# A change to a kernel

A Trainium2 kernel in raw Bass. Each change is traced through the code before it is run; then its result is given, and at the end why.

## The inputs

From the reference program:

~~~python
D_MODEL = 1024
BATCH = 1
SEQ = 512
DEPTH = 2
GRID_W = 64
EPS = 1e-6
A_HEADS = 8
A_KV_HEADS = 2
A_HEAD_DIM = 64
A_GROUP = A_HEADS // A_KV_HEADS
A_BLOCK = 128
ROPE_THETA = 10000.0
ROPE_FREQS = A_HEAD_DIM // 4
DN_HEADS = 8
DN_DK = 64
DN_DV = 64
DN_CONV_W = 5
DN_CHUNK = 64
D_FF = 2816
FFN_CONV_W = 3
N_BRANCH = 2
A_Q = A_HEADS * A_HEAD_DIM
A_KV = A_KV_HEADS * A_HEAD_DIM
DN_QK = DN_HEADS * DN_DK
DN_V = DN_HEADS * DN_DV
SPLIT_SIZES = (A_Q, A_KV, A_KV, DN_QK, DN_QK, DN_V, 2 * DN_HEADS, 2 * DN_HEADS, DN_V, N_BRANCH * D_MODEL)
N_IN = A_Q + 2 * A_KV + 2 * DN_QK + 2 * DN_V + 4 * DN_HEADS + N_BRANCH * D_MODEL
N_MEM = 256
HEAD_DIM = 128
RET_HEADS = D_MODEL // (2 * HEAD_DIM)
RET_DK = HEAD_DIM
RET_DV = HEAD_DIM
RET_CHUNK = 128
ROPE_BASE = 10000.0
HG_HEADS = D_MODEL // (2 * HEAD_DIM)
HG_DK = HEAD_DIM
HG_DV = HEAD_DIM
HG_CHUNK = 64
F_FLOOR = 1e-6
DSA_HEADS = D_MODEL // HEAD_DIM
DSA_HD = HEAD_DIM
DSA_BRANCHES = ((128, 1), (512, 4), (2048, 16))
def setup_inputs(seed=0):
    out = dict(first_inputs(seed))
    for name, value in second_inputs(seed + 1).items():
        if name != "x":
            out[name + "_2"] = value
    return out
def setup_inputs(seed=0):
    import zlib
    import numpy as np
    out = dict(_drawn_inputs(seed))
    spreads = {}
    factors = {'q_norm_g': 8.0,
     'k_norm_g': 8.0,
     'ev_ret_norm_g_2': 7.442,
     'ev_hg_norm_g_2': 7.356,
     'od_q_norm_g_2': 8.0,
     'od_k_norm_g_2': 8.0,
     'xa_norm_g_2': 8.0,
     'xa_mem_norm_g_2': 8.0,
     'xa_q_norm_g_2': 8.0,
     'xa_k_norm_g_2': 8.0,
     'ffn_conv_b_2': 8.0}
    for name, (base, spread) in spreads.items():
        noise = np.random.default_rng([zlib.crc32(name.encode()), seed]).standard_normal(out[name].shape)
        drawn = base * np.exp(spread * noise) if base else spread * noise
        out[name] = jnp.asarray(drawn.astype(out[name].dtype))
    for name, factor in factors.items():
        out[name] = (out[name] * factor).astype(out[name].dtype)
    return out
~~~

## The kernel

This version passes the check below. Parts that the changes do not touch are left out, as marked.

~~~python
from contextlib import ExitStack, contextmanager
import numpy as np
import concourse.bass as bass
from concourse import mybir
P = 128
D_MODEL, SEQ, DEPTH = 1024, 512, 2
KB = D_MODEL // P
NCH = SEQ // P
EPS = 1e-6
A_HEADS, A_KV, A_HD = 8, 2, 64
DN_HEADS, DN_D, DN_CONV_W = 8, 64, 5
D_FF = 2816
# ... lines 13 to 43 left out
def build(nc, w_k8, w_k12, w_k10, xT, memT, par, cst, even, odd, outT, scratch, stop=None, dump=None):
    F, R = mybir.dt.float32, mybir.dt.float32r
    ALU, ACT, AX = mybir.AluOpType, mybir.ActivationFunctionType, mybir.AxisListType
    MUL, ADD, SUB = ALU.mult, ALU.add, ALU.subtract
    ctx = ExitStack()
    with ctx:
        def sb(name, shape, dtype=F):
# ... lines 51 to 54 left out
        def sem(name):
            return ctx.enter_context(nc.semaphore(name))
        X = sb("X", [P, KB * SEQ])
        H_LO, = views(("H_LO", KB * SEQ))
        H = sb("H", [P, KB * SEQ])
        W_LO = views(*((f"W_LO{s}", SLAB_TILES * P) for s in range(SLOTS)))
        SLAB = [sb(f"SLAB{s}", [P, SLAB_TILES * P]) for s in range(SLOTS)]
        ACT_HI, ACT_LO, H_LO2, H_HI = views(("ACT_HI", 12 * SEQ), ("ACT_LO", 12 * SEQ), ("H_LO2", KB * SEQ),
                                            ("H_HI", KB * SEQ))
        ARENA = sb("ARENA", [P, 40 * SEQ])
        CONST = sb("CONST", [P, CST_N])
        PARAM = sb("PARAM", [P, PAR_N])
        SQ = sb("SQ", [P, 2 * SEQ])
        RT = sb("RT", [P, 2 * SEQ])
        QF, KF, VF = sb("QF", [P, SEQ]), sb("KF", [P, SEQ]), sb("VF", [P, SEQ])
        KTOK, VTOK = sb("KTOK", [P, SEQ]), sb("VTOK", [P, SEQ])
        W_HI = views(*((f"W_HI{s}", SLAB_TILES * P) for s in range(SLOTS)))
        WORK = sb("WORK", [P, 7168])
        GROW = sb("GROW", [16, SEQ])
        GTOK = sb("GTOK", [P, NCH * 48])
        COLS = sb("COLS", [P, 5 * 64])
        PC = sb("PC", [P, 5 * 16])
        STAT = sb("STAT", [P, 64])
        PSUM = ctx.enter_context(nc.psum_tensor("PSUM", [P, 8 * SEQ], F))
        BANK = [PSUM[:, b * SEQ:(b + 1) * SEQ] for b in range(8)]
        def A(i, n=SEQ):
            return ARENA[:, bass.ds(i * SEQ, n)]
        def blk(t, i, n=SEQ, w=SEQ):
            return t[:, bass.ds(i * w, n)]
        def C(name, j=0, n=None):
            a, w = CST[name]
            return CONST[:, a + j * P:a + j * P + (n or P)]
        def eps_col(m):
            return CONST[:, CST["eps"][0] + EPS_MULT.index(m):CST["eps"][0] + EPS_MULT.index(m) + 1]
        def G(name, j=0, w=1):
            return PARAM[:, bass.ds(j * 1 + PAR[name][0], w)]
        def tiles(ap, n):
            return ap.rearrange("p (n c) -> p n c", n=n)
        def spread(ap, n):
            return ap.unsqueeze(2).broadcast_to([ap.shape[0], ap.shape[1], n])
        def each(ap, n):
            return ap.unsqueeze(1).broadcast_to([ap.shape[0], n, ap.shape[1]])
        mm = nc.tensor.matmul
        par_in, x_in, mem_in, even_in, odd_in = (sem(n) for n in ("par_in", "x_in", "mem_in", "even_in", "odd_in"))
        slab_in = [sem(f"slab_in{s}") for s in range(SLOTS)]
        slab_split = [sem(f"slab_split{s}") for s in range(SLOTS)]
        h_hi, h_split = sem("h_hi"), sem("h_split")
        bank_full = [sem(f"bank_full{b}") for b in range(4)]
        bank_free = [sem(f"bank_free{b}") for b in range(4)]
        h_ready, out_done = sem("h_ready"), sem("out_done")
        sq_done, ss_done, rt_done = sem("sq_done"), sem("ss_done"), sem("rt_done")
        dve_step, act_step, pool_step = sem("dve_step"), sem("act_step"), sem("pool_step")
        tap_done, conv_done, silu_done, act_ready = (sem(n) for n in ("tap_done", "conv_done", "silu_done", "act_ready"))
        normed, rot_done, qk_ready, v_ready = sem("normed"), sem("rot_done"), sem("qk_ready"), sem("v_ready")
        tok_psum, tok_ready = sem("tok_psum"), sem("tok_ready")
# ... lines 110 to 115 stand in the diff
            "xt_psum", "tt", "ks", "r", "vn", "vz", "su", "s", "o", "oback", "osum", "y", "zero", "kd")}
        ev = {n: sem("ev_" + n) for n in (
            "lb", "lbe", "sc", "scm", "kv", "state", "o", "osum", "mean", "cen", "y", "f", "lnf", "cum", "diff", "e", "qk",
            "kl", "kd", "cumx", "xi")}
        od = {n: sem("od_" + n) for n in ("row", "row_psum", "rowc", "rows_out", "band_in", "band_used")}
        block = ctx.enter_context(nc.Block())
        class Need:
            def __init__(self):
                self.seen, self.turn, self.per = {}, None, {}
            def __call__(self, s, n=1):
                k = s.name
                self.seen[k] = self.seen.get(k, 0) + n
                if self.turn is None:
                    return self.seen[k]
                if k not in self.per:
                    raise AssertionError(f"{k} is not counted in this loop")
                return self.turn * self.per[k] + self.seen[k]
            skip = __call__
            @contextmanager
            def loop(self, eng, count, per):
                self.per = {s.name: n for s, n in per.items()}
                start = {k: self.seen.get(k, 0) for k in self.per}
                with eng.Fori(0, count) as i:
                    self.turn = i
                    yield i
                    self.turn = None
                moved = {k: self.seen.get(k, 0) - start[k] for k in self.per}
                assert moved == self.per, (moved, self.per)
                for k, n in self.per.items():
                    self.seen[k] = start[k] + n * count
                self.per = {}
        taken = {}
        def banks_taken(eng, need, stage):
            for b in range(4):
                eng.wait_ge(bank_free[b], taken[stage][b])
                need.seen[bank_free[b].name] = taken[stage][b]
        need_sp, need_pe, need_act, need_dve, need_pool = (Need() for _ in range(5))
        slot_free = [None] * SLOTS
        def gemm_sp(sp, src, first, slabs, width, halves=False):
            turns, rest = slabs // SLOTS, slabs % SLOTS
            bank = [2 * (s % 2) + 1 if halves else s for s in range(SLOTS)]
            per = 2 if halves else 1
            before = [need_sp.seen.get(bank_full[bank[s]].name, 0) + (s // 2 if halves else 0) for s in range(SLOTS)]
            def load(s, i):
                sp.dma_start(SLAB[s][:, 0:width * P],
                             src[bass.ds(i * SLOTS + (first + s), 1)].rearrange("o p n -> (o p) n")).then_inc(slab_in[s], 16)
            for s in range(SLOTS):
                if slot_free[s] is not None:
                    sp.wait_ge(*slot_free[s])
                load(s, 0)
            with sp.Fori(1, turns) as i:
                for s in range(SLOTS):
                    sp.wait_ge(bank_full[bank[s]], i * per + (before[s] + 1 - per))
                    load(s, i)
            for s in range(rest):
                sp.wait_ge(bank_full[bank[s]], before[s] + turns)
                load(s, turns)
            for s in range(SLOTS):
                slot_free[s] = (bank_full[bank[s]], before[s] + 1 + (turns - 1 + (s < rest)) * per)
            for b in range(4):
                need_sp.skip(bank_full[b], turns * per + (b < rest))
        def split_weights(pool, slabs, width=KB):
            need = need_pool
            def turn(count):
                for s in range(count):
                    raw, hi, lo = (t[s][:, 0:width * P] for t in (SLAB, W_HI, W_LO))
                    value = pool.to_reg(need(slab_in[s], 16))
                    apart(pool)
                    pool.wait_ge(slab_in[s], value)
                    nc.gpsimd.tensor_scalar(hi, raw, 1.0, 0.0, MUL, ADD).then_inc(pool_step, 1)
                    pool.wait_ge(pool_step, need(pool_step))
                    nc.gpsimd.tensor_tensor(lo, raw, hi.bitcast(F), SUB).then_inc(slab_split[s], 1)
            with need.loop(pool, slabs // SLOTS, {slab_in[s]: 16 for s in range(SLOTS)} | {pool_step: SLOTS}):
                turn(SLOTS)
            turn(slabs % SLOTS)
        def whole_slabs(slabs):
            for s in range(SLOTS):
                need_pool.skip(slab_in[s], 16 * (slabs // SLOTS))
        def gemm_pe(pe, slabs, rhs, kb=KB, n=SEQ, halves=False, ready=None, after=None):
            need = need_pe
            exact = isinstance(rhs, tuple)
            base = need.seen.get(ready.name, 0) if ready is not None else 0
            def turn(count, after=None):
                for s in range(count):
                    if exact:
                        pe.wait_ge(slab_split[s], need(slab_split[s]))
                        need.skip(slab_in[s], 16)
                    else:
                        pe.wait_ge(slab_in[s], need(slab_in[s], 16))
                    b = 2 * (s % 2)
                    for b, k0, k1 in ((b, 0, kb // 2), (b + 1, kb // 2, kb)) if halves else ((s, 0, kb),):
                        pe.wait_ge(bank_free[b], need(bank_free[b]))
                        out = BANK[b][:, 0:n]
                        for k in range(k0, k1):
                            w, w_hi, w_lo = (t[s][:, k * P:(k + 1) * P] for t in (SLAB, W_HI, W_LO))
                            if s == 0 and ready is not None:
                                pe.wait_ge(ready, base + k + 1)
                            if exact:
                                mm(out, w_hi, rhs[0](k), start=k == k0, stop=False)
                                mm(out, w_hi, rhs[1](k), start=False, stop=False)
                                last = mm(out, w_lo, rhs[0](k), start=False, stop=k == k1 - 1)
                            else:
                                last = mm(out, w, rhs(k), start=k == k0, stop=k == k1 - 1)
                        last.then_inc(bank_full[b], 1)
                    if after is not None:
                        after(s)
            per = {bank_free[b]: 2 if halves else 1 for b in range(4)} | {slab_in[s]: 16 for s in range(SLOTS)} | \
                ({slab_split[s]: 1 for s in range(SLOTS)} if exact else {})
            whole = slabs // SLOTS - (after is not None)
            if whole == 1:
                turn(SLOTS)
            elif whole:
                with need.loop(pe, whole, per):
                    turn(SLOTS)
            turn(SLOTS if after is not None else slabs % SLOTS, after)
            if ready is not None:
                need.skip(ready, kb)
# ... lines 233 to 236 left out
        def h_block(k):
            return blk(H, k)
# ... lines 239 to 244 left out
        def skip_banks(need, turns, banks=(0, 1, 2, 3), n=1):
            for b in banks:
                need.skip(bank_full[b], turns * n)
        def copy_out_act(act, turns, first, func=ACT.Copy, n=SEQ, last=4):
            need = need_act
            with need.loop(act, turns, {bank_full[b]: 1 for b in range(4)}) as i:
                for b in range(4):
                    value = act.to_reg(need(bank_full[b]))
                    apart(act)
                    act.wait_ge(bank_full[b], value)
                    nc.scalar.activation(A(i * 4 + (first + b), n), BANK[b][:, 0:n], func
                                         ).then_inc(bank_free[b], 1)
        def add_to_x_dve(dve, turns=range(KB // 4)):
            need = need_dve
            for i in turns:
                for b in range(4):
                    dve.wait_ge(bank_full[b], need(bank_full[b]))
                    xb = blk(X, i * 4 + b)
# ... lines 263 to 281 left out
        def squares_late(k):
            return A(12 + k)
        def h_hi_act(k, hi=H_HI):
            nc.scalar.activation(blk(hi, k), blk(H, k), ACT.Copy).then_inc(h_hi, 1)
# ... lines 286 to 297 left out
        def h_lo_dve(dve, k, lo, hi=H_HI):
            dve.wait_ge(h_hi, need_dve(h_hi))
            nc.vector.tensor_tensor(blk(lo, k), blk(H, k), blk(hi, k).bitcast(F), SUB).then_inc(h_split, 1)
# ... lines 301 to 316 left out
        def norms_act(act, *specs):
            need = need_act
            for c in specs:
                n = c["n"]
                def turn(i, count):
                    for s in range(count):
                        for j in range(c["per"]):
                            last = nc.scalar.activation(SQS[s][:, j * n:(j + 1) * n],
                                                        A(i * (2 * c["per"]) + (c["first"] + s * c["per"] + j), n), ACT.Square)
# ... lines 326 to 353 left out
        def norms_dve(dve, *specs):
            need = need_dve
            for c in specs:
                n = c["n"]
                def turn(i, count):
                    for s in range(count):
# ... lines 360 to 363 left out
                        for j in range(c["per"]):
                            x = A(i * (2 * c["per"]) + (c["first"] + s * c["per"] + j), n)
# ... lines 366 to 412 left out
        def attend_act(act, jobs, biased=False):
# ... lines 414 to 422 left out
            for t, job in enumerate(jobs):
# ... lines 424 to 426 left out
                nc.scalar.activation(PROBT[t % 2][:, 0:job["keys"]], TURNED[t % 2][:, 0:job["keys"]], ACT.Copy
# ... lines 428 to 468 left out
        def conv_act(act):
            need = need_act
            def silu(i, b):
# ... lines 472 to 474 left out
                nc.scalar.activation(A(i * 4 + (6 + b)), A(i * 4 + (6 + b)), ACT.Silu).then_inc(bank_free[b], 1)
            per = {bank_full[b]: 1 for b in range(4)} | {conv_done: 4}
            with need.loop(act, 3, per) as i:
                for b in range(4):
                    value = act.to_reg(need(bank_full[b]))
                    apart(act)
                    act.wait_ge(bank_full[b], value)
                    nc.scalar.activation(A(i * 4 + (6 + b)), BANK[b][:], ACT.Identity,
# ... lines 483 to 486 left out
        def conv_dve(dve):
# ... lines 488 to 500 left out
            skip_banks(need, 5)
            skip_banks(need, 1, (0, 1, 2))
        conv_name = [None]
        def w_in_pe(pe):
            split_pe_h()
            gemm_pe(pe, W_IN_SLABS, h_parts(H_LO2), ready=h_split)
# ... lines 507 to 511 left out
        def tail_act(act):
            for b, to in enumerate((4, 5, 22)):
                act.wait_ge(bank_full[b], need_act(bank_full[b]))
                nc.scalar.activation(A(to), BANK[b][:], ACT.Copy).then_inc(bank_free[b], 1)
# ... lines 516 to 532 left out
        def grid_act(act):
# ... lines 534 to 536 left out
            nc.scalar.activation(VTOK[:], BANK[2][:], ACT.Copy).then_inc(tok_ready, 1)
            norms_act(act, *grid_norms(delta_l[0]))
            norms_done(act)
            with need.loop(act, 4, attend_counts(GRID_JOBS)[1]) as b:
                attend_act(act, GRID_JOBS)
                nc.scalar.activation(A(b), BANK[7][:], ACT.Copy).then_inc(oc_done, 1)
        def grid_pe(pe):
# ... lines 544 to 550 left out
            rope_pe(pe, A(4))
# ... lines 552 to 554 left out
            with need.loop(pe, 4, per) as b:
                rope_pe(pe, A(b))
                pe.wait_ge(qk_ready, need(qk_ready))
                attend_pe(pe, GRID_JOBS)
        def grid_dve(dve, l):
# ... lines 560 to 562 left out
            rope_dve(dve, A(4), KF)
            c = attend_counts(GRID_JOBS)[2]
            with need.loop(dve, 4, c | {rot_done: 1, dve_step: c[dve_step] + 2}) as b:
                rope_dve(dve, A(b), QF)
# ... lines 567 to 600 left out
        def delta_prep_act(act):
# ... lines 602 to 612 left out
            nc.scalar.activation(tiles(GTOK[:], NCH), tiles(BANK[4], NCH)[:, :, 0:48], ACT.Copy).then_inc(dn["gtok"], 1)
            act.wait_ge(dn["cum_psum"], need(dn["cum_psum"]))
            nc.scalar.activation(cols64(CUM), BANK[5][:, 0:64], ACT.Copy)
# ... lines 616 to 618 left out
            nc.scalar.activation(GROW[:], BANK[6][0:16, :], ACT.Copy).then_inc(dn["grow"], 1)
# ... lines 620 to 639 left out
        def delta_prep_dve(dve, l):
# ... lines 641 to 650 left out
            nc.vector.tensor_tensor(cols64(E_REST), BANK[5][:, 64:128], cols64(CUM), SUB).then_inc(dn["cols"], 1)
# ... lines 652 to 665 left out
        def delta_act(act):
# ... lines 667 to 671 left out
            with need.loop(act, DN_HEADS // 2, per) as p:
                nc.scalar.activation(KF[:], A(p + 10), ACT.Copy)
                nc.scalar.activation(QF[:], A(p + 6), ACT.Copy).then_inc(qk_ready, 1)
                act.wait_ge(tok_psum, need(tok_psum))
                nc.scalar.activation(KTOK[:], BANK[4][:], ACT.Copy)
                nc.scalar.activation(VTOK[:], BANK[5][:], ACT.Copy).then_inc(tok_ready, 1)
# ... lines 678 to 683 left out
                for level in range(NL):
                    if level:
                        for d in range(2):
                            act.wait_ge(dn["x_psum"], need(dn["x_psum"]))
                            nc.scalar.activation(XS[d], pair2(BA[d]), ACT.Copy).then_inc(dn["x"], 1)
                    if level < NL - 1:
                        for d in range(2):
                            act.wait_ge(dn["tr_psum"], need(dn["tr_psum"]))
                            nc.scalar.activation(TM[d], pair2(BA[d]), ACT.Copy).then_inc(dn["t"], 1)
                for step in range(NCH):
                    for d in range(2):
                        n = step if d == 0 else NCH - 1 - step
                        act.wait_ge(dn["vn"], need(dn["vn"]))
                        for hh in range(2):
                            last = nc.scalar.activation(VNZ[d][:, hh * 192:hh * 192 + 64],
                                                        BANK[BA[d] + 1][:, hh * 64:hh * 64 + 64], ACT.Copy,
# ... lines 700 to 702 left out
                nc.scalar.activation(SQ[:, SEQ:], BANK[3][:], ACT.Copy).then_inc(dn["oback"], 1)
# ... lines 704 to 797 left out
        def delta_dve(dve, l):
# ... lines 799 to 802 left out
            with need.loop(dve, DN_HEADS // 2, per) as p:
# ... lines 804 to 812 left out
                for d in range(2):
                    dve.wait_ge(dn["gb"], need(dn["gb"]))
                    nc.vector.tensor_tensor(four(XS[d]), four(pair2(BA[d])), pc8_by_head(CUM, d), SUB).then_inc(dve_step, 1)
# ... lines 816 to 818 left out
                for d in range(2):
# ... lines 820 to 826 left out
                    nc.vector.tensor_tensor(tiles(TT[d], 8), each(C("ident"), 8), tiles(CT[d], 8), SUB
# ... lines 828 to 834 left out
                for level in range(1, NL):
                    for d in range(2):
                        dve.wait_ge(dn["xt_psum"], need(dn["xt_psum"]))
                        nc.vector.tensor_tensor(TT[d], TT[d], pair2(BB[d]), SUB).then_inc(dn["tt"], 1)
# ... lines 839 to 841 left out
                        dve.wait_ge(dn["ks"], need(dn["ks"]))
                        for hh in range(2):
                            c0, c1 = hh * 64, hh * 64 + 64
                            last = nc.vector.scalar_tensor_tensor(RR[d][:, c0:c1], BANK[BA[d]][:, c0:c1], pcol(NEG_EG, d, n, hh),
                                                                  VTOK[:, n * P + c0:n * P + c1], MUL, ADD)
                        last.then_inc(dn["r"], 1)
                    for d, n in enumerate(order):
                        dve.wait_ge(dn["su"], need(dn["su"]))
                        if step:
                            dve.wait_ge(dn["s"], need(dn["s"], 1))
                        for hh in range(2):
                            h0, h1 = hh * 64, hh * 64 + 64
                            last = nc.vector.scalar_tensor_tensor(ST[d][h0:h1, h0:h1], ST[d][h0:h1, h0:h1],
                                                                  pcol(E_TOT, d, n, hh, h0, h1), BANK[d][h0:h1, h0:h1], MUL, ADD)
                        last.then_inc(dn["s"], 1)
                need.skip(dn["s"], 2)
                dve.wait_ge(dn["oback"], need(dn["oback"]))
                nc.vector.tensor_tensor(QF[:], BANK[2][:], SQ[:, SEQ:], ADD).then_inc(dn["osum"], 1)
                dve.wait_ge(rt_done, need(rt_done))
                nc.vector.reciprocal(RT[:, 0:SEQ], RT[:, 0:SEQ]).then_inc(dve_step, 1)
                dve.wait_ge(dve_step, need(dve_step))
                nc.vector.scalar_tensor_tensor(KF[:], QF[:], G(f"dn_g{l}"), RT[:, 0:SEQ], MUL, MUL).then_inc(dve_step, 1)
                dve.wait_ge(dve_step, need(dve_step))
                nc.vector.tensor_tensor(A(p + 6), KF[:], A(p + 18), MUL).then_inc(dn["y"], 1)
        def delta_pool(pool):
            need = need_pool
            per = {dn["pc"]: 1, tok_ready: 1, dn["decay"]: 2, dn["lvl1"]: 2, dn["x_psum"]: 2 * (NL - 1), dn["y"]: 1}
            with need.loop(pool, DN_HEADS // 2, per) as p:
                nc.gpsimd.tensor_copy(VF[:], A(p + 14)).then_inc(v_ready, 1)
                nc.gpsimd.memset(WORK[:, 6912:7168], 0.0).then_inc(dn["zero"], 1)
                pool.wait_ge(dn["pc"], need(dn["pc"]))
                for d in range(2):
                    pool.wait_ge(dn["decay"], need(dn["decay"]))
                    nc.gpsimd.tensor_tensor(tiles(QKD[d], 8), tiles(XS[d], 8), each(C(INCL[d]), 8), MUL
                                            ).then_inc(dn["scaled"], 1)
                pool.wait_ge(tok_ready, need(tok_ready))
                for d in range(2):
                    last = nc.gpsimd.tensor_tensor(KD[d].rearrange("p (n h c) -> p n h c", n=NCH, h=2),
                                                   KTOK[:].rearrange("p (n h c) -> p n h c", n=NCH, h=2),
                                                   pc8(E_REST, d).unsqueeze(3).broadcast_to([P, NCH, 2, 64]), MUL)
                last.then_inc(dn["kd"], 1)
                for level in range(1, NL):
                    for d in range(2):
                        if level == 1:
                            pool.wait_ge(dn["lvl1"], need(dn["lvl1"]))
                        else:
                            pool.wait_ge(dn["x_psum"], need(dn["x_psum"]))
                        nc.gpsimd.tensor_tensor(tiles(CT[d], 8), tiles(AT[d], 8), each(C(LEV[d], level), 8), MUL
                                                ).then_inc(dn["ct"], 1)
                need.skip(dn["x_psum"], 2)
                pool.wait_ge(dn["y"], need(dn["y"]))
        def gates_pe(pe):
            need = need_pe
# ... lines 895 to 906 stand in the diff
                act.wait_ge(mixed_ready, need_act(mixed_ready))
                h_hi_act(k)
            skip_banks(need_act, 2)
        def gates_dve(dve, l):
# ... lines 911 to 917 stand in the diff
                for nb in range(4):
                    ya, yd = 2 * (nb % 2), 2 * (nb % 2) + 1
                    dve.wait_ge(bank_full[ya], need(bank_full[ya]))
                    nc.vector.tensor_tensor(QF[:], BANK[ya][:], A(i * 4 + (10 + nb)), MUL
                                            ).then_inc(bank_free[ya], 1)
                    dve.wait_ge(bank_full[yd], need(bank_full[yd]))
                    nc.vector.tensor_tensor(KF[:], BANK[yd][:], A(i * 4 + (18 + nb)), MUL
                                            ).then_inc(bank_free[yd], 1)
                    dve.wait_ge(bank_free[ya], need(bank_free[ya]))
                    dve.wait_ge(bank_free[yd], need(bank_free[yd]))
                    nc.vector.tensor_tensor(blk(H, i * 4 + nb), QF[:], KF[:], ADD).then_inc(mixed_ready, 1)
                    dve.wait_ge(mixed_ready, need(mixed_ready))
            for k in range(KB):
                h_lo_dve(dve, k, H_LO)
            add_to_x_dve(dve)
        GT, UP = [QF, KF], [VF, KTOK]
        def ffn_pe(pe, stage, last=False):
            split_pe_h()
            taken[f"up{stage}"] = [need_pe.seen[bank_free[b].name] + 1 for b in range(4)]
            for part, blocks in enumerate(FFN_PARTS):
                gemm_pe(pe, 2 * blocks, h_parts(H_LO), ready=None if part else h_split)
                gemm_pe(pe, KB, (rhs_of(ACT_HI), rhs_of(ACT_LO)), kb=blocks, ready=act_ready,
                        after=rms_between(pe, h_block) if part and not last else None)
            taken[f"ffn{stage}"] = [need_pe.seen[bank_free[b].name] + 1 for b in range(4)]
        def ffn_act(act, stage, conv, bias):
            need = need_act
            both = bias is None
            banks_taken(act, need, f"up{stage}")
            per = {bank_full[b]: 1 for b in range(4)} | {bank_free[b]: 1 for b in range(4)} | {act_ready: 2}
            first = 0
            for blocks in FFN_PARTS:
                with need.loop(act, blocks // 2, per) as i:
                    for s in range(2):
                        g, v = 2 * s, 2 * s + 1
                        value = act.to_reg(need(bank_full[g]))
                        apart(act)
                        act.wait_ge(bank_full[g], value)
                        if both:
                            nc.scalar.activation(GT[s][:], BANK[g][:], ACT.Identity, scale=G(conv, (i * 2 + (first + s)) * 6 + 1)
                                                 ).then_inc(tap_done, 1)
                            value = act.to_reg(need(bank_full[v]))
                            apart(act)
                            act.wait_ge(bank_full[v], value)
                            nc.scalar.activation(UP[s][:], BANK[v][:], ACT.Identity, scale=G(conv, (i * 2 + (first + s)) * 6 + 4)
                                                 ).then_inc(tap_done, 1)
                        else:
                            need.skip(bank_full[v])
                            nc.scalar.activation(GT[s][:], BANK[g][:], ACT.Identity, scale=G(conv, (i * 2 + (first + s)) * 3 + 2),
                                                 bias=G(bias, i * 2 + (first + s))).then_inc(tap_done, 1)
                        act.wait_ge(bank_free[g], need(bank_free[g]))
                        nc.scalar.activation(GT[s][:], GT[s][:], ACT.Silu if both else ACT.Gelu_apprx_tanh).then_inc(silu_done, 1)
                        need.skip(bank_free[v])
                        act.wait_ge(act_ready, need(act_ready))
                first += blocks
                skip_banks(need, KB // 4)
                for b in range(4):
                    need.skip(bank_free[b], KB // 4)
        def ffn_dve(dve, stage, conv, bias):
# ... lines 976 to 979 left out
            per = {tap_done: 4 if both else 2, dve_step: 8 if both else 4, silu_done: 2, bank_free[1]: 1, bank_free[3]: 1} | \
                ({} if both else {bank_full[1]: 1, bank_full[3]: 1, act_ready: 2})
            first = 0
            for blocks in FFN_PARTS:
                with need.loop(dve, blocks // 2, per) as i:
                    for s in range(2):
# ... lines 986 to 1003 left out
                        else:
                            dve.wait_ge(bank_full[v], need(bank_full[v]))
                            nc.vector.tensor_tensor(UP[s][:], GT[s][:], BANK[v][:], MUL).then_inc(bank_free[v], 1)
                            dve.wait_ge(bank_free[v], need(bank_free[v]))
                        hi, lo = blk(ACT_HI, i * 2 + s), blk(ACT_LO, i * 2 + s)
                        nc.vector.tensor_copy(hi, UP[s][:]).then_inc(dve_step, 1)
                        dve.wait_ge(dve_step, need(dve_step))
                        nc.vector.tensor_tensor(lo, UP[s][:], hi.bitcast(F), SUB).then_inc(act_ready, 1)
# ... lines 1012 to 1014 left out
                skip_banks(need, blocks // 2, (0, 1, 2, 3) if both else (0, 2))
# ... lines 1016 to 1034 left out
        def ret_act(act):
# ... lines 1036 to 1039 left out
            with need.loop(act, EV_HEADS, per) as h:
# ... lines 1041 to 1043 left out
                nc.scalar.activation(KTOK[:], BANK[4][:], ACT.Copy, scale=CONST[:, bass.ds(h + CST["zeta"][0], 1)])
                nc.scalar.activation(VTOK[:], BANK[5][:], ACT.Copy).then_inc(tok_ready, 1)
                act.wait_ge(ev["o"], need(ev["o"]))
                nc.scalar.activation(QF[:], BANK[2][:], ACT.Copy).then_inc(ev["osum"], 1)
# ... lines 1048 to 1051 left out
        def ret_pe(pe):
# ... lines 1053 to 1056 left out
            with need.loop(pe, EV_HEADS, per) as h:
                mm(BANK[0][:], C("rot_perm"), A(h), start=True, stop=True)
                mm(BANK[1][:], C("rot_perm"), A(h + 4), start=True, stop=True).then_inc(rot_done, 1)
# ... lines 1060 to 1086 left out
        def ret_dve(dve):
# ... lines 1088 to 1091 left out
            with need.loop(dve, EV_HEADS, per) as h:
                nc.vector.tensor_tensor(QF[:], A(h), E_("cosr", 0, SEQ), MUL)
                nc.vector.tensor_tensor(KF[:], A(h + 4), E_("cosr", 0, SEQ), MUL).then_inc(dve_step, 1)
# ... lines 1095 to 1108 left out
                nc.vector.tensor_tensor(KF[:], QF[:], BANK[3][:], SUB).then_inc(ev["cen"], 1)
# ... lines 1110 to 1114 left out
                nc.vector.tensor_tensor(blk(H, h), KF[:], A(h + 20), MUL).then_inc(ev["y"], 1)
                dve.wait_ge(ev["y"], need(ev["y"]))
        def ret_pool(pool):
            need = need_pool
            banks_taken(pool, need, "even")
            with need.loop(pool, EV_HEADS, {ev["y"]: 1}) as h:
                nc.gpsimd.tensor_copy(VF[:], A(h + 8)).then_inc(v_ready, 1)
                pool.wait_ge(ev["y"], need(ev["y"]))
        LB, OML = STAT[:, 16:20], STAT[:, 20:24]
        def bound_dve(dve):
# ... lines 1125 to 1132 left out
            for j in range(3):
                last = nc.vector.tensor_tensor(ex_[j], raw[j], mx, SUB)
# ... lines 1135 to 1157 left out
        def hgrn_act(act):
            need = need_act
            per = {ev["f"]: 1, ev["diff"]: NLV + 1, ev["kl"]: NLV, ev["cumx"]: 1, tok_psum: 1, ev["o"]: 1, ss_done: 1}
            with need.loop(act, EV_HEADS, per):
# ... lines 1162 to 1172 left out
                nc.scalar.activation(KTOK[:], BANK[6][:], ACT.Copy)
                nc.scalar.activation(VTOK[:], BANK[7][:], ACT.Copy).then_inc(tok_ready, 1)
                act.wait_ge(ev["o"], need(ev["o"]))
                nc.scalar.activation(VF[:], BANK[2][:], ACT.Copy)
# ... lines 1177 to 1214 left out
        def halves(t, b):
# ... lines 1216 to 1218 left out
        def hgrn_dve(dve):
# ... lines 1220 to 1223 left out
            with need.loop(dve, EV_HEADS, per) as h:
                nc.vector.tensor_scalar(SQ[:, 0:SEQ], A(h + 28), STAT[:, bass.ds(h + 20, 1)], STAT[:, bass.ds(h + 16, 1)],
# ... lines 1226 to 1236 left out
                def diff(level):
                    if level <= NLV:
                        lo, hi, edge = halves(CUMF, LEVELS[level - 1])
                        dlo, dhi, _ = halves(DIFF[(level - 1) % 2], LEVELS[level - 1])
                        nc.vector.tensor_tensor(dlo, edge, lo, SUB)
                        nc.vector.tensor_tensor(dhi, hi, edge, SUB).then_inc(ev["diff"], 1)
                    else:
                        end = tiles(CUMF, NCH)[:, :, P - 1:P].broadcast_to([P, NCH, P])
                        nc.vector.tensor_tensor(tiles(DIFF[NLV % 2], NCH), end, tiles(CUMF, NCH), SUB).then_inc(ev["diff"], 1)
# ... lines 1246 to 1273 left out
                nc.vector.tensor_tensor(blk(H, h + 4), KF[:], A(h + 24), MUL).then_inc(ev["y"], 1)
                dve.wait_ge(ev["y"], need(ev["y"]))
        def hgrn_pool(pool):
            need = need_pool
            need.skip(ev["sc"], EV_HEADS)
            with need.loop(pool, EV_HEADS, {ev["e"]: NLV + 1, ev["sc"]: NLV + 1, ev["y"]: 1, ev["f"]: 1}) as h:
                nc.gpsimd.tensor_copy(QF[:], A(h + 12)).then_inc(v_ready, 1)
                nc.gpsimd.tensor_copy(VF[:], A(h + 16)).then_inc(v_ready, 1)
# ... lines 1282 to 1317 left out
        def rows_act(act):
            need = need_act
            with need.loop(act, OD_HEADS, {od["row_psum"]: 1, od["rows_out"]: 16}) as h:
                act.wait_ge(od["row_psum"], need(od["row_psum"]))
                nc.scalar.activation(ROWC, PSUM[:, 4 * SEQ:4 * SEQ + TOEP_W], ACT.Copy).then_inc(od["rowc"], 1)
# ... lines 1323 to 1327 left out
        def dsa_pool(pool):
# ... lines 1329 to 1331 left out
            with need.loop(pool, OD_HEADS, {tok_ready: 1, od["band_used"]: 1}) as h:
                band = scratch[bass.ds(h, 1), P - 1:P - 1 + P * (TOEP_W - 1)].rearrange("o (p c) -> (o p) c", c=TOEP_W - 1)
                pool.dma_start(BAND, band[:, 0:SEQ]).then_inc(od["band_in"], 16)
                nc.gpsimd.tensor_copy(VF[:], A(h + 16)).then_inc(v_ready, 1)
                pool.wait_ge(tok_ready, need(tok_ready))
                pool.wait_ge(od["band_used"], need(od["band_used"]))
        def dsa_act(act):
# ... lines 1339 to 1343 left out
            with need.loop(act, OD_HEADS, per) as h:
                nc.scalar.activation(QF[:], A(h), ACT.Copy).then_inc(qk_ready, 1)
                act.wait_ge(tok_psum, need(tok_psum))
                nc.scalar.activation(VTOK[:], BANK[2][:], ACT.Copy).then_inc(tok_ready, 1)
                attend_act(act, OD_JOBS, True)
                nc.scalar.activation(blk(H, h), BANK[7][:], ACT.Copy).then_inc(h_ready, 1)
# ... lines 1350 to 1361 left out
        def dsa_dve(dve):
# ... lines 1363 to 1365 left out
            with need.loop(dve, OD_HEADS, attend_counts(OD_JOBS, True)[2] | {od["band_in"]: 16, od["band_used"]: 1}) as h:
                nc.vector.tensor_copy(KF[:], A(h + 8)).then_inc(qk_ready, 1)
# ... lines 1368 to 1381 left out
        def xa_act(act, l):
            need = need_act
            copy_out_act(act, 2, 8, n=N_MEM)
            rms_act(act, X, h_block, SEQ, f"mixed{l}", H_LO2)
# ... lines 1386 to 1391 left out
            with need.loop(act, XA_HEADS, per) as h:
                nc.scalar.activation(Q2[:], A(h * 2, 2 * SEQ), ACT.Copy).then_inc(qk_ready, 1)
                act.wait_ge(tok_psum, need(tok_psum))
                nc.scalar.activation(VTOK[:], BANK[2][:], ACT.Copy).then_inc(tok_ready, 1)
                attend_act(act, XA_JOBS)
                nc.scalar.activation(blk(H, h * 2), BANK[7][:], ACT.Copy).then_inc(h_ready, 1)
                nc.scalar.activation(blk(H, h * 2 + 1), BANK[3][:], ACT.Copy).then_inc(h_ready, 1)
            need.skip(h_ready, KB)
            act.wait_ge(h_ready, h_written[f"xa{l}"])
            for k in range(KB):
                h_hi_act(k, ACT_HI)
            skip_banks(need, 2)
# ... lines 1404 to 1406 left out
        def out_pe(pe):
            gemm_pe(pe, 4, h_parts(H_LO, ACT_HI), ready=h_split)
            rms_pe(pe, mem_square, N_MEM)
            need_pe.seen[h_split.name] -= KB
            gemm_pe(pe, 4, h_parts(H_LO, ACT_HI), ready=h_split)
        def out_act(act, l):
# ... lines 1413 to 1416 left out
            for k in range(KB):
                h_hi_act(k, ACT_HI)
            act.wait_ge(mem_in, 16 * (l + 1))
            rms_act(act, MEM, mem_square, N_MEM)
        def out_dve(dve, l):
            for k in range(KB):
                h_lo_dve(dve, k, H_LO, ACT_HI)
# ... lines 1424 to 1426 left out
        def xa_pe(pe, l):
            need = need_pe
            need_pe_h(pe)
            gemm_pe(pe, 8, rhs_of(MEMH, N_MEM), n=N_MEM)
            rms_pe(pe, h_block)
            gemm_pe(pe, 8, rhs_of(MEMH, N_MEM), n=N_MEM)
            split_pe_h()
            gemm_pe(pe, 8, h_parts(H_LO, H_LO2), ready=h_split)
# ... lines 1435 to 1448 left out
            gemm_pe(pe, 8, h_parts(H_LO, ACT_HI), ready=h_split, after=rms_between(pe, squares_late))
            taken[f"xa_done{l}"] = [need.seen[bank_free[b].name] + 1 for b in range(4)]
        def xa_dve(dve, l):
            need = need_dve
            skip_banks(need, 4)
            rms_dve(dve, X, H, SEQ, f"xa_g{l}", H_LO, H_LO2)
            skip_banks(need, 2)
            banks_taken(dve, need, f"xa{l}")
            norms_dve(dve, *xa_norms(l))
            with need.loop(dve, XA_HEADS, attend_counts(XA_JOBS)[2]) as h:
                for j in range(2):
                    last = nc.vector.tensor_copy(K2[:, j * N_MEM:(j + 1) * N_MEM], A(h * 2 + (8 + j), N_MEM))
                last.then_inc(qk_ready, 1)
                attend_dve(dve, XA_JOBS)
            for k in range(KB):
                h_lo_dve(dve, k, H_LO, ACT_HI)
            add_to_x_dve(dve)
        def xa_pool(pool, l):
            need = need_pool
            banks_taken(pool, need, f"xa{l}")
            with need.loop(pool, XA_HEADS, {tok_ready: 1}) as h:
                nc.gpsimd.tensor_copy(VF[:, 0:N_MEM], A(h * 2 + 16, N_MEM))
                nc.gpsimd.tensor_copy(VF[:, N_MEM:], A(h * 2 + 17, N_MEM)).then_inc(v_ready, 1)
                pool.wait_ge(tok_ready, need(tok_ready))
        def out_xa_pool(pool, l):
            split_weights(pool, KB)
            whole_slabs(2 * KB)
            split_weights(pool, KB)
            xa_pool(pool, l)
            pool.wait_ge(h_ready, h_written[f"xa{l}"])
            split_weights(pool, KB)
        def ffn_pool(pool):
            for blocks in FFN_PARTS:
                split_weights(pool, 2 * blocks)
                split_weights(pool, KB, blocks)
        @block.tensor
        def _(pe):
# ... lines 1486 to 1497 left out
            for l in range(DEPTH):
                split_pe_h()
                if l == 0:
                    gemm_pe(pe, 32, h_parts(H_LO), ready=h_split)
                    ret_pe(pe)
                    hgrn_pe(pe)
                else:
                    gemm_pe(pe, 24, h_parts(H_LO), ready=h_split)
# ... lines 1506 to 1514 left out
        def _(act):
# ... lines 1516 to 1530 left out
            for l in range(DEPTH):
                rms_act(act, X, h_block, SEQ, "ffn20" if l else "ffn11", H_HI)
                if l == 0:
                    copy_out_act(act, 5, 0)
                    copy_out_act(act, 2, 20, ACT.Silu)
                    copy_out_act(act, 1, 28, ACT.Sigmoid)
                    ret_act(act)
                    bound_act(act)
                    hgrn_act(act)
                else:
                    copy_out_act(act, 6, 0)
                    rows_act(act)
                    dsa_act(act)
                out_act(act, l)
                skip_banks(need_act, 2)
                xa_act(act, l)
                rms_act(act, X, squares_late, SEQ, f"xa_done{l}", H_HI)
                ffn_act(act, f"2{l}", f"gconv{l}", f"gbias{l}")
        @block.vector
        def _(dve):
            for b in range(4):
                nc.vector.memset(STAT[:, 60 + b:61 + b], 0.0).then_inc(bank_free[b], 1)
            for s in range(2):
                nc.vector.memset(STAT[:, 58 + s:59 + s], 0.0).then_inc(normed, 1)
            need_dve.skip(normed, 2)
            dve.wait_ge(par_in, need_dve(par_in, 32))
            for l in range(DEPTH):
                rms_dve(dve, X, H, SEQ, f"mix_g{l}", H_LO2)
                conv_name[0] = f"conv{l}"
                conv_dve(dve)
                grid_dve(dve, l)
                delta_prep_dve(dve, l)
                delta_dve(dve, l)
                gates_dve(dve, l)
                rms_dve(dve, X, H, SEQ, f"ffn_g{l}", H_LO)
                ffn_dve(dve, f"1{l}", f"fconv{l}", None)
            for l in range(DEPTH):
                rms_dve(dve, X, H, SEQ, f"mix2_g{l}", H_LO)
                if l == 0:
                    skip_banks(need_dve, 8)
                    ret_dve(dve)
                    bound_dve(dve)
                    hgrn_dve(dve)
                else:
                    skip_banks(need_dve, 6)
                    rows_dve(dve)
                    dsa_dve(dve)
                out_dve(dve, l)
                xa_dve(dve, l)
                rms_dve(dve, X, H, SEQ, f"ffn2_g{l}", H_LO)
                ffn_dve(dve, f"2{l}", f"gconv{l}", f"gbias{l}")
        @block.gpsimd
        def _(pool):
            need = need_pool
            pool.wait_ge(par_in, need_pool(par_in, 32))
            for l in range(DEPTH):
                split_weights(pool, W_IN_SLABS)
# ... lines 1588 to 1596 stand in the diff
                pool.dma_start(ARENA[:, 36 * SEQ:36 * SEQ + n], src).then_inc(done, 16)
                pool.dma_start(MEM.rearrange("p (k n) -> p k n", k=KB), memT.rearrange("(k p) n -> p k n", p=P)
                               ).then_inc(mem_in, 16)
            split_weights(pool, 32)
            tables("even", even, EVEN_N, even_in)
            ret_pool(pool)
            hgrn_pool(pool)
            need.skip(tok_ready, 2 * EV_HEADS)
            out_xa_pool(pool, 0)
            ffn_pool(pool)
            split_weights(pool, 24)
            tables("odd", odd, ODD_N, odd_in)
            dsa_pool(pool)
            pool.wait_ge(h_ready, h_written["mixer1"])
            out_xa_pool(pool, 1)
            ffn_pool(pool)
        @block.sync
        def _(sp):
            sp.dma_start(X[:].rearrange("p (k n) -> p k n", k=KB), xT.rearrange("(k p) n -> p k n", p=P)).then_inc(x_in, 16)
            sp.dma_start(CONST[:], cst).then_inc(par_in, 16)
            sp.dma_start(PARAM[:], par).then_inc(par_in, 16)
            at = at_down = 0
            layers = [((W_IN_SLABS, False), (16, False), (KB, True), (KB, False))] * 2 + [((n + 5 * KB, False),) for n in (32, 24)]
            for products in layers:
                for slabs, halves in products:
                    gemm_sp(sp, w_k8, at, slabs, KB, halves)
                    at += slabs
                for blocks, w_down in zip(FFN_PARTS, (w_k12, w_k10)):
                    gemm_sp(sp, w_k8, at, 2 * blocks, KB)
                    at += 2 * blocks
                    gemm_sp(sp, w_down, at_down, KB, blocks)
                at_down += KB
            for b in range(4):
                sp.wait_ge(bank_free[b], taken["ffn21"][b])
            sp.dma_start(outT.rearrange("(k p) n -> p k n", p=P), X[:].rearrange("p (k n) -> p k n", k=KB)).then_inc(out_done, 16)
            sp.wait_ge(out_done, 16)
def tiles_of(w, columns_):
    k = w.shape[0]
    blocks = w.reshape(k // P, P, w.shape[1] // P, P).transpose(2, 0, 1, 3)
    return blocks[columns_]
def slabs_of(t, width):
    t = t.reshape(-1, width, P, P)
    return np.ascontiguousarray(t.transpose(0, 2, 1, 3)).reshape(t.shape[0], P, width * P)
def by_channel(v):
    return v.reshape(-1, P).T
def constants():
    f = np.float32
    i = np.arange(P)
    out = {"ident": np.eye(P), "ones": np.ones((P, P)), "mean": np.full((P, P), 1.0 / P)}
    out["half"] = (i[:, None] // 64 == i[None, :] // 64)
    grid = np.zeros((P, P))
    for m in range(P):
        first = (m // 16) % 2 == 0
        grid[m + 16 if first else m - 16, m] = -1.0 if first else 1.0
# ... lines 1651 to 1771 left out
~~~

## The check

Each version is built for the chip and then run in the instruction-level simulator with its race detector on. The run must end, and the outputs must be finite and agree with the reference within bounds. A version can fail by a data race, a semaphore race, a deadlock, NaN or inf, wrong values, a read of memory that it has not written, or a refusal by the build. The simulator fills memory that was never written with NaN and refuses most reads of bytes that still belong to an earlier tile.

## Change 1, to the kernel above

~~~diff
--- before.py
+++ after.py
@@ -110,6 +110,7 @@
         s_done, max_done, p_done, pn_done, pt_done, ptc_done, o_done, oc_done = (
             sem(n) for n in ("s_done", "max_done", "p_done", "pn_done", "pt_done", "ptc_done", "o_done", "oc_done"))
         mixed_ready = sem("mixed_ready")
+        y_hi, y_split = sem("y_hi"), sem("y_split")
         dn = {n: sem("dn_" + n) for n in (
             "logit", "exps", "gates", "gtok_psum", "gtok", "cum_psum", "cum_exp", "cols", "grow_psum", "grow",
             "pc", "masks", "kk", "at", "qd", "gb", "arg", "decay", "scaled", "gp", "gpe", "ct", "lvl1", "tr_psum", "t", "x_psum", "x",
@@ -895,12 +896,16 @@
             pe.wait_ge(dn["y"], need(dn["y"], 4))
             gemm_pe(pe, 16, h_parts(H_LO), ready=h_split)
             taken[f"gates{delta_l[0]}"] = [need.seen[bank_free[b].name] + 1 for b in range(4)]
-            gemm_pe(pe, 8, lambda k: A(k) if k < 4 else A(6 + k - 4), halves=True)
+            gemm_pe(pe, 8, (lambda k: blk(H_LO2, k), lambda k: blk(H_LO, k)), halves=True, ready=y_split)
             gemm_pe(pe, 8, h_parts(H_LO), ready=h_split, after=rms_between(pe, squares_late))
             taken[f"out{delta_l[0]}"] = [need.seen[bank_free[b].name] + 1 for b in range(4)]
+        def branch(k):
+            return A(k) if k < 4 else A(6 + k - 4)
         def gates_act(act):
             for k in range(KB):
                 h_hi_act(k)
+            for k in range(KB):
+                nc.scalar.activation(blk(H_LO2, k), branch(k), ACT.Copy).then_inc(y_hi, 1)
             copy_out_act(act, 4, 10, ACT.Sigmoid)
             skip_banks(need_act, 2, n=2)
             for k in range(KB):
@@ -911,7 +916,12 @@
             need = need_dve
             for k in range(KB):
                 h_lo_dve(dve, k, H_LO)
-            skip_banks(need, 4)
+            skip_banks(need, 3)
+            for b in range(4):
+                dve.wait_ge(bank_full[b], need(bank_full[b]))
+            for k in range(KB):
+                dve.wait_ge(y_hi, need(y_hi))
+                nc.vector.tensor_tensor(blk(H_LO, k), branch(k), blk(H_LO2, k).bitcast(F), SUB).then_inc(y_split, 1)
             banks_taken(dve, need, f"gates{l}")
             per = {bank_full[b]: 2 for b in range(4)} | {bank_free[b]: 2 for b in range(4)} | {mixed_ready: 4}
             with need.loop(dve, 2, per) as i:
@@ -1588,9 +1598,7 @@
                 delta_l[0] = l
                 delta_pool_start(pool)
                 delta_pool(pool)
-                split_weights(pool, 16)
-                whole_slabs(KB)
-                split_weights(pool, KB)
+                split_weights(pool, 16 + 2 * KB)
                 ffn_pool(pool)
             def tables(stage, src, n, done):
                 banks_taken(pool, need, stage)
~~~

### Trace

1. Hunks in order.
 - Hunk 1 adds semaphores `y_hi` and `y_split`.
 - Hunk 2 makes the 8-slab halves product exact: `rhs` is `(blk(H_LO2, k), blk(H_LO, k))` with `ready=y_split`. It adds `branch(k)` (A(0..3), A(6..9)), and ScalarE copies `branch(k)` into `H_LO2` before the gate copy-out.
 - Hunk 3 turns the DVE's skip of four bank rounds into a skip of three and four waits. DVE then writes `blk(H_LO, k) = branch - H_LO2`.
 - Hunk 4 has Pool split 16 + 16 = 32 slabs in one loop.

2. Where do the views lie? `views` itself is left out, so sizes must decide.
 - Per partition, X 16 KiB, H 16, SLAB 24, ARENA 80 and WORK 28 make 164 KiB. SQ, RT, QF to VTOK, GROW and the rest bring it near 187 KiB before CONST and PARAM.
 - Separate storage for H_LO (16), W_LO (24), ACT_HI/ACT_LO/H_LO2/H_HI (80) and W_HI (24) would add 144 KiB. That cannot fit in about 208 KiB.
 - So each `views` call overlays the allocation that follows it: H_LO on H, W_LO on SLAB, W_HI on WORK, and the four names on ARENA.
 - The last group sums to 12+12+8+8 = 40 blocks, exactly `40 * SEQ`. In listed order, ACT_HI is A(0..11), ACT_LO A(12..23), H_LO2 A(24..31) and H_HI A(32..39).
 - Other uses fit. The input product keeps its low part in H_LO2 while its outputs end at A(22). The 32-slab product fills A(0..31), so it uses H_LO and H_HI only.

3. Semaphore counts for the exact product. `gemm_pe(pe, 8, ..., halves=True, ready=y_split)`: `whole` is 2, `after` is None, so a loop of two turns runs.
 - Slab 0 waits `base + k + 1` for k = 0..7, up to base + 8. Turn 1 waits the same values, already met.
 - After it `need.skip(ready, kb)` adds 8, which matches DVE's eight increments per layer.
 - `per` includes `slab_split` at 1 and `slab_in` at 16 per slot, and `exact` is true for the tuple. Bank frees remain 2 per bank per turn. Counts agree.

4. Pool. Old: 16, then 8 skipped, then 8. New: 32 slabs, eight trips of four slots, `slab_in` 16 each.
 - SP reloads slot s only after `bank_full[bank[s]]` with bank 1 or 3 for halves, which is the second half of some slab.
 - For s = 0 the value `before + 1 + (i-1)*2` is slab 0's second half; for s = 2, `s // 2` adds one. A slot is reloaded after its matmuls, so W_HI and W_LO are rewritten only after PE is through with them. PE waits `slab_split`. This closes.

5. Could the waits form a cycle? ScalarE order is eight h_hi, eight y_hi, then the copy-out. DVE does eight h_lo, which need only h_hi. PE's gate product needs h_split and frees from the copy-out. DVE then waits for the fourth gate round's `bank_full`, which PE gives. y_hi was already issued. No cycle appears.

6. DVE overwriting H_LO: are the gate matmuls finished reading it? DVE has skipped three rounds and waits on all four banks of the fourth. `last.then_inc(bank_full[b], 1)` sits on the closing matmul, and matmuls complete in program order. The first write of y's low part is therefore safe.

7. ScalarE reads A(6..9), which DVE writes with `dn["y"]`. In `gates_act` nothing waits on that. Whether `delta_act` waits per head stands in left-out lines 700 to 702 or nearby, so this stays undecided and carries no weight.

8. Does anything else write A(24..31) while H_LO2 holds y's high part? `copy_out_act(act, 4, 10, ACT.Sigmoid)` writes `A(i * 4 + (10 + b))`.
 - Trip 0: A(10..13). Middle trip 2: A(18..21). Last trip 3: A(22), A(23), A(24), A(25).
 - A(24) and A(25) are `blk(H_LO2, 0)` and `blk(H_LO2, 1)`. The two sigmoid blocks land on y's high parts of k = 0 and 1.

9. Is that write ordered against the readers? ScalarE writes A(24) after `bank_full[2]` of round four, signalling `bank_free[2]`.
 - DVE reads `blk(H_LO2, 0).bitcast(F)` after `bank_full[0..3]` of round four and `y_hi`. It does not wait `bank_free[2]` first; `banks_taken` comes after the eight subtractions. ScalarE's write and DVE's read both follow the same PE signal and nothing orders them.
 - PE in slab 0 waits `bank_free[0]`, which covers only the copy to A(22), and y_split, which follows DVE's subtraction. It reads `blk(H_LO2, 0)` with no wait on `bank_free[2]`. A second unordered pair.
 - The gate blocks are genuinely needed: DVE later multiplies by `A(i * 4 + (18 + nb))`, reaching A(25), so the region is really shared.

10. The other operand, H_LO, overlays H. DVE's loop writes `blk(H, i * 4 + nb)` after `bank_full[ya]` and `bank_full[yd]` of one slab.
 - First trip, nb = 0: after slab 0 it writes H block 0. PE's slabs 1 to 7 still read `blk(H_LO, 0)` as y's low part.
 - Nothing holds PE's slab 1 matmuls, on banks 2 and 3, against this write. Middle, nb = 3: block 3 is written after slab 3 while slabs 4 to 7 read it. Last, i = 1, nb = 3: block 7 is written after slab 7, safe.
 - The former right operand lay in ARENA, so early writes of H were harmless then. Now they collide.

11. Operand legality: the DVE subtraction has SBUF inputs at partition 0, output a float32r view as in `h_lo_dve`. The ScalarE copy has the form of `h_hi_act`. Nothing is refused there.

12. Weighing. Two overlaps stand: gate blocks A(24), A(25) against H_LO2, and mixed H blocks against H_LO. Both would also give wrong values, but each is an access pair without order on every schedule, and a race detector meets it before the final comparison. The layout is inferred from sizes, with strong agreement. The forecast is a data race, first most likely on A(24) between ScalarE's sigmoid write and DVE's read.

Verdict before the run: it fails with a data race (chance of passing: 4 in 100).

### Result

The version read memory that it had not written, or went out of bounds.

~~~text
RuntimeError: Attempt to read data for sbuf tensor H_LO2 (id: 19) accessed memory that's potentially conflicting with
  - ARENA (line 51, 
~~~

## Trying a fix

Step 8 found it: `H_LO2` (id 19) and `ARENA` (allocated at line 51; the message is cut there) share A(24) and A(25), overwritten by sigmoids. Step 10 names a second overlap. Both parts of y need blocks outside the gates and H; A(26..31), A(4..5) and y's own blocks provide them.

~~~diff
--- before.py
+++ after.py
@@ -897,15 +897,19 @@
             gemm_pe(pe, 16, h_parts(H_LO), ready=h_split)
             taken[f"gates{delta_l[0]}"] = [need.seen[bank_free[b].name] + 1 for b in range(4)]
-            gemm_pe(pe, 8, (lambda k: blk(H_LO2, k), lambda k: blk(H_LO, k)), halves=True, ready=y_split)
+            gemm_pe(pe, 8, (y_high, y_low), halves=True, ready=y_split)
             gemm_pe(pe, 8, h_parts(H_LO), ready=h_split, after=rms_between(pe, squares_late))
             taken[f"out{delta_l[0]}"] = [need.seen[bank_free[b].name] + 1 for b in range(4)]
         def branch(k):
             return A(k) if k < 4 else A(6 + k - 4)
+        def y_high(k):
+            return blk(H_LO2, k + 2) if k < 6 else blk(ACT_HI, k - 2)
+        def y_low(k):
+            return blk(ACT_HI, k if k < 4 else k + 2)
         def gates_act(act):
             for k in range(KB):
                 h_hi_act(k)
+            copy_out_act(act, 4, 10, ACT.Sigmoid)
             for k in range(KB):
-                nc.scalar.activation(blk(H_LO2, k), branch(k), ACT.Copy).then_inc(y_hi, 1)
-            copy_out_act(act, 4, 10, ACT.Sigmoid)
+                nc.scalar.activation(y_high(k), branch(k), ACT.Copy).then_inc(y_hi, 1)
             skip_banks(need_act, 2, n=2)
             for k in range(KB):
@@ -922,5 +926,5 @@
             for k in range(KB):
                 dve.wait_ge(y_hi, need(y_hi))
-                nc.vector.tensor_tensor(blk(H_LO, k), branch(k), blk(H_LO2, k).bitcast(F), SUB).then_inc(y_split, 1)
+                nc.vector.tensor_tensor(y_low(k), branch(k), y_high(k).bitcast(F), SUB).then_inc(y_split, 1)
             banks_taken(dve, need, f"gates{l}")
             per = {bank_full[b]: 2 for b in range(4)} | {bank_free[b]: 2 for b in range(4)} | {mixed_ready: 4}
~~~

Gates keep A(10..25). The high part takes A(26..31), A(4) and A(5); the low part replaces y in place, and H is free for mixing. Copying y after the gate copy-out puts the reads of A(6..9) behind PE's wait on `dn["y"]`, settling step 7. All counts stay. The main risk is a left-out use of A(4), A(5) or A(26..31), or the inferred order of the views; later printed users write those blocks afresh. Chance of passing: 85 in 100.

The patched version passed the check.

The pass confirms that y's two parts can live in those blocks and that no left-out line collides with them in the simulator; that, and the order of the views, had been guessed. The patch cures both overlaps and keeps the exact product. It gives up copying y while the gate product runs. DVE's four fourth-round `bank_full` waits remain, though `y_hi` now implies them. The patched version was not run on a chip.

## Why change 1 failed

The deciding rule is the check's stated refusal of bytes that belong to another tile: bytes written through `ARENA` may not be read through `H_LO2`. Before the change PE read y straight from A(0..3) and A(6..9), outside the gates' A(10..25), and nothing used `H_LO2` during that phase. A chip would be harmed too: by the code, slab 1 multiplies weights by gate values in place of block 0 of y's high part (not run).

The trace in hindsight. Steps 8 and 9 reached the cause, but step 12 chose the wrong kind of failure. It said the race detector "meets it before the final comparison" and never weighed the stated refusal to read another tile's bytes, although the write goes through ARENA and the read through H_LO2.

Step 9 stopped at slab 0, which waits on `bank_free[0]`. `b = 2 * (s % 2)` sends slab 1 to banks 2 and 3, and `pe.wait_ge(bank_free[b], need(bank_free[b]))` puts its read of `blk(H_LO2, 0)` on bank 2 after the sigmoid write of A(24). That read is ordered and wrong on every schedule, so it is more than a race. Step 12's claim that both pairs lack order on every schedule therefore overlooked the certain read. The message names no reader, so whether DVE or PE met the refusal first stays open.

Step 10's second fault, DVE writing `blk(H, i * 4 + nb)` under PE's reads of H_LO, was not reported by the failing run. The patched version does not have it: `y_low` puts the low part in ACT_HI blocks 0 to 3 and 6 to 9, over the branch data itself.

To carry over. When a change parks an operand in a named view laid over another buffer, list every block written through the other name until the last read, and follow the later slabs' bank waits. If the overwrite is ordered before a read, expect the ownership refusal rather than only a race.
